# A change to a kernel

A Trainium2 kernel in raw Bass. Each change is traced through the code before it is run; then its result is given, and at the end why.

## The inputs

From the reference program:

~~~python
D_MODEL = 1024
BATCH = 1
SEQ = 1024
DEPTH = 1
DEC_BATCH = 8
DEC_SEQ = 4
PAST_LEN = 8192
PAGE_SIZE = 128
HEAD_DIM = 64
D_A = D_MODEL // 2
N_HEADS_A = D_A // HEAD_DIM
DILATED_PATTERNS = ((128, 1), (512, 4), (2048, 16))
MAX_WINDOW = max(w for w, _ in DILATED_PATTERNS)
BAND_BLOCK = 128
POOL_WINDOWS = (2, 4, 8, 16)
N_POOL_GROUPS = len(POOL_WINDOWS)
D_B = D_MODEL // 4
POOL_GROUP_DIM = D_B // N_POOL_GROUPS
POOL_BUF = max(POOL_WINDOWS) - 1
D_C = D_MODEL // 4
N_HEADS_C = D_C // HEAD_DIM
N_MEM = 256
D_MIX = D_A + D_B + D_C
D_IN = 3 * D_A + D_B + D_C
SPLITS = (D_A, 2 * D_A, 3 * D_A, 3 * D_A + D_B)
N_EXPERT_GROUPS = 4
EXPERTS_PER_GROUP = 8
TOP_K_INNER = 2
D_EXPERT = D_MODEL // 4
DN_ALPHA = (2.0 * DEPTH) ** 0.25
DN_BETA = (8.0 * DEPTH) ** -0.25
LN_EPS = 1e-5
ATTN_SCALE = HEAD_DIM ** -0.5
kernel_name = "hymba_dilated_pool_hmoe_step"
~~~

The reference program's inputs, by name, type and shape:

~~~text
x_prompt: float32 [1, 1024, 1024]
x_sample: float32 [8, 4, 1024]
cache_win_k: float32 [1, 8, 2048, 8, 64]
cache_win_v: float32 [1, 8, 2048, 8, 64]
state_pool: float32 [1, 8, 15, 256]
cache_mem_k: float32 [1, 8, 256, 4, 64]
cache_mem_v: float32 [1, 8, 256, 4, 64]
mem_prompt: float32 [1, 256, 1024]
w_in: float32 [1, 1024, 2048]
w_mem_kv: float32 [1, 1024, 512]
w_pool: float32 [1, 4, 64, 64]
pool_scale: float32 [1, 256]
w_o: float32 [1, 1024, 1024]
ln1_g: float32 [1, 1024]
ln1_b: float32 [1, 1024]
ln2_g: float32 [1, 1024]
ln2_b: float32 [1, 1024]
w_r1: float32 [1, 1024, 4]
b_r1: float32 [1, 4]
w_r2: float32 [1, 4, 1024, 8]
b_r2: float32 [1, 4, 8]
w_gate: float32 [1, 4, 8, 1024, 256]
w_up: float32 [1, 4, 8, 1024, 256]
w_down: float32 [1, 4, 8, 256, 1024]
~~~

## The kernel

This version passes the check below. Parts that the changes do not touch are left out, as marked.

~~~python
from contextlib import ExitStack
import concourse.bass as bass
import numpy as np
from concourse import mybir
F32 = mybir.dt.float32
F32R = mybir.dt.float32r
U32 = mybir.dt.uint32
ALU = mybir.AluOpType
ACT = mybir.ActivationFunctionType
AX = mybir.AxisListType
P = 128
D = 1024
KT = D // P
SEQ = 1024
DB, DT = 8, 4
SMP = DB * DT
TOK = SEQ + SMP
CH = SEQ // P + 1
# ... lines 19 to 21 left out
N_MEM = 256
WB = 2048
PB = 15
# ... lines 25 to 32 left out
FAR = [16 * j + t for j in range((WB - 512) // 16) for t in range(DT)]
# ... lines 34 to 41 left out
NPAIR = 2 * TOK
# ... lines 43 to 49 left out
def shape_constants():
    slopes = 2.0 ** (-8.0 * np.arange(1, HA + 1) / HA)
    p, u = np.arange(P)[:, None], np.arange(SEQ)[None, :]
    dist = p + SEQ - P - u
    table = np.stack([distance_bias(dist) + s * np.maximum(dist, 0) for s in slopes])
    b, h, t = np.meshgrid(np.arange(4), np.arange(HA), np.arange(DT), indexing="ij")
# ... lines 56 to 59 left out
    for g in range(2):
        kb, kt = np.arange(SMP)[None, :] // DT, np.arange(SMP)[None, :] % DT
# ... lines 62 to 72 left out
    small = np.concatenate([np.eye(P), tri, np.ones((P, P)), iota, inv.reshape(P, 34),
                            1.0 + np.arange(P)[:, None] + P * np.arange(CH)[None, :],
                            (np.arange(P)[:, None] + P * np.arange(CH)[None, :] < TOK)], axis=1)
# ... lines 76 to 79 left out
        self.eng, self.sem, self.n = eng, sem, 0
# ... lines 81 to 84 left out
def build(nc, I, O):
    ctx = ExitStack()
    with ctx:
        def sem(name):
            return ctx.enter_context(nc.semaphore(name))
        def overlay(name, off, a, b):
            with ExitStack() as place:
                if off:
                    place.enter_context(nc.sbuf_tensor(name + "_before", [P, off], F32))
                t = place.enter_context(nc.sbuf_tensor(name, [P, a * b], F32R))
            return t[:, :].rearrange("p (a b) -> p a b", a=a)
        XH, XL = overlay("x_high", 27024, KT, TOK), overlay("x_low", 18576, KT, TOK)
# ... lines 97 to 99 left out
        CATH, CATL = overlay("cat_high", 8448, KT, TOK), overlay("cat_low", 18576, KT, TOK)
# ... lines 101 to 107 left out
        PS = ctx.enter_context(nc.psum_tensor("psum", [P, 8 * 512], F32))
        CS = ctx.enter_context(nc.sbuf_tensor("consts", [P, 4 * P + 34 + 2 * CH], F32))
        ST = ctx.enter_context(nc.sbuf_tensor("stats", [P, 420], F32))
        h1_d = nc.dram_tensor("h1_d", [TOK, D], F32, kind="Internal").ap()
        pair_d = nc.dram_tensor("pair_d", [NPAIR, D], F32, kind="Internal").ap()
        def at(off, *dims):
            n = int(np.prod(dims))
            v, = (t[:, off - lo:off - lo + n] for lo, hi, t in arenas if lo <= off and off + n <= hi)
            if len(dims) == 2:
                v = v.rearrange("p (a b) -> p a b", a=dims[0])
            elif len(dims) == 3:
                v = v.rearrange("p (a b c) -> p a b c", a=dims[0], b=dims[1])
            elif len(dims) == 4:
                v = v.rearrange("p (a b c d) -> p a b c d", a=dims[0], b=dims[1], c=dims[2])
            return v
        def bank(n):
            return PS[:, 512 * n:512 * n + 512]
        ident, tri, ones, iota = (CS[:, P * n:P * n + P] for n in range(4))
        pool_inv = CS[:, 4 * P:4 * P + 34].rearrange("p (a b) -> p a b", a=2)
        tok1 = CS[:, 4 * P + 34:4 * P + 34 + CH]
        valid = CS[:, 4 * P + 34 + CH:4 * P + 34 + 2 * CH]
        QT, KTT, QC, UH = at(0, 4, TOK), at(4224, 4, TOK), at(8448, 2, TOK), 16
        V = at(10560, CH, D_A)
        KM, VM = at(15168, 2, N_MEM), at(15680, 2, D_C)
        UP = at(16192, 2, UH + SEQ)
        US = at(16192 + 2 * (UH + SEQ), 2, DB, PB + DT)
        USF = at(16192 + 2 * (UH + SEQ), 2 * DB, PB + DT)
        SS = at(16192, 2, 960)
        CAT = at(18576, KT, TOK)
        PA, PBUF = at(18576 + 6 * TOK, 2, UH + SEQ), at(18576 + 2 * TOK, 2, UH + SEQ)
        XF, WF = at(18576, KT, TOK), [at(35472 + 8192 * s, KT, 512) for s in range(2)]
        MT = at(39568, KT, N_MEM)
        RING = [27024, 27024 + 4096]
        SP = [at(x, 1024) for x in (35472, 36496, 37520, 38544, 41616, 42640)]
        PTB = [at(39568 + 512 * s, 4, P) for s in range(4)]
        PTS = at(18576 + 6 * TOK, 2, 8, P)
        TB = [[at(43664 + 2048 * a + 1024 * b, 1024) for b in range(2)] for a in range(2)]
        QBD = at(47760, 2, 4, 4, 32)
        QBM = at(48784, 2, DB, 32)
        PMS, PTM = at(49296, N_MEM), at(49552, 2, P)
# ... lines 148 to 150 left out
        SA, SBF = at(27024 + 3584, 2, DB, PB + DT), at(31120 + 3584, 2, DB, PB + DT)
# ... lines 152 to 171 left out
        MN, DEN, RD = ST[:, 0:96], ST[:, 96:192], ST[:, 192:288]
# ... lines 173 to 182 left out
        EB = at(35365, BLOCKS).bitcast(U32)
        OPOS, OVAL = at(15872 + 512, 2, CH), at(15872 + 530, 2, CH, 4)
        OLF, OLI = at(16500, 4), at(16504, 2).bitcast(U32)
        OPRE = [at(16510, NE), at(16542, NE)]
        OTMP = at(18576, BLOCKS, NE)
        s_const, s_bias = sem("s_const"), sem("s_bias")
        s_xk = [sem(f"s_xk{k}") for k in range(KT)]
        s_w = [sem(f"s_w{g}") for g in range(5)]
        s_mem, s_state = sem("s_mem"), sem("s_state")
        s_proj, s_hi, s_lo = sem("s_proj"), sem("s_hi"), sem("s_lo")
# ... lines 193 to 206 stand in the diff
        s_std, s_nrm, s_z, s_h1 = sem("s_std"), sem("s_nrm"), sem("s_z"), sem("s_h1")
        s_ht, s_hte, s_rt = sem("s_ht"), sem("s_hte"), sem("s_rt")
        s_h1d = sem("s_h1d")
        s_M, s_rank, s_oh, s_ohx, s_idx = sem("s_M"), sem("s_rank"), sem("s_oh"), sem("s_ohx"), sem("s_idx")
        s_rx, s_ra = sem("s_rx"), sem("s_ra")
        s_gf = [[sem(f"s_gf{i}_{h}") for h in range(2)] for i in range(4)]
        s_wd = [sem(f"s_wd{i}") for i in range(5)]
        s_gx = [sem(f"s_gx{i}") for i in range(5)]
        s_past = sem("s_past")
        s_wh, s_wl = sem("s_wh"), sem("s_wl")
# ... lines 217 to 231 left out
        def row_sum(c):
# ... lines 233 to 235 left out
            return PS[:, 1024 * (j % 4):1024 * (j % 4) + 1024]
# ... lines 237 to 249 left out
        def parts(high, low, *ix):
            return tuple(t[(slice(None),) + ix] for t in (high, low))
        def proj_tile(dest3, grp, col):
            sl = W_SLOT[W_G[grp]]
            return [(d, lambda k, c=col, sl=sl: parts(WH[sl], WL[sl], k, slice(c, c + P)),
                     lambda k, a=a, n=n: parts(XH, XL, k, slice(a, a + n)), W_G[grp], s, P, n)
                    for d, a, n, s in dest3]
        W3 = TOK // 3
        for dest, grp, scale in ((QT, "q", QS), (KTT, "k", 1.0)):
            for m in range(4):
                proj += proj_tile([(dest[:, m, a:a + W3], a, W3, scale) for a in range(0, TOK, W3)], grp, m * P)
        for c in range(CH):
            proj.append((V[0:rows(c), c, :], lambda k, c=c: parts(XH, XL, k, slice(c * P, c * P + rows(c))),
                         lambda k: parts(WH[0], WL[0], k, slice(0, 512)), W_G["v"], 1.0, rows(c), 512))
        for m in range(2):
            proj += proj_tile([(QC[:, m, a:a + W3], a, W3, QS) for a in range(0, TOK, W3)], "u", D_B + m * P)
        for m in range(2):
            proj += proj_tile([(UP[:, m, UH:UH + W3], 0, W3, 1.0), (UP[:, m, UH + W3:UH + 2 * W3], W3, W3, 1.0),
                               ((UP[:, m, UH + 2 * W3:UH + SEQ], US[:, m, :, PB:PB + DT]), 2 * W3, W3, 1.0)], "u", m * P)
        n_x = len(proj)
        for m in range(2):
            proj.append((KM[:, m, :], lambda k, m=m: WF[0][:, k, m * P:m * P + P], lambda k: MT[:, k, :], W_G["m"], 1.0, P, N_MEM))
        for m in range(2):
            proj.append((VM[:, m, :], lambda k, m=m: MT[:, k, m * P:m * P + P], lambda k: WF[0][:, k, 256:512], W_G["m"], 1.0, P, N_MEM))
        NPROJ = len(proj)
        last_of = {g: max(n for n, t in enumerate(proj) if t[3] == g) for g in range(5)}
        def proj_out(n, copy):
            d, _, _, _, _, m, w = proj[n]
            src = bank(n % 8)[0:m, 0:w]
            if isinstance(d, tuple):
                copy(d[0], src[:, 0:w - SMP])
                return copy(d[1], src[:, w - SMP:w].rearrange("p (b t) -> p b t", t=DT))
            return copy(d, src)
# ... lines 283 to 298 left out
        def rest(dve, j):
            _, _, full, high, low = splits[j]
            dve.wait_ge(s_hi, j + 1)
            nc.vector.tensor_tensor(low, full, high.bitcast(F32), ALU.subtract).then_inc(s_lo, 1)
# ... lines 303 to 313 left out
        units = [("w", hp, i) for hp in range(4) for i in range(8)] + [("c", hp, i) for hp in range(2) for i in range(8)]
        NU = len(units)
        items = []
        unit_items = []
        for u, (kind, hp, i) in enumerate(units):
            nb = i + 1 if kind == "w" else 2
# ... lines 320 to 322 left out
        on_act = [units[u][0] == "w" or n % 2 == 1 for n, (u, _, _) in enumerate(items)]
# ... lines 324 to 341 left out
        xnum = {e: n for n, e in enumerate(xlist)}
        xbank = {e: 6 + (u + 1) % 2 for u in range(-1, NU) for e in extra[u]}
        x_before = [sum(len(extra[w]) for w in range(-1, u)) for u in range(NU)]
        ring_user = [e for e in xlist if e[0] in ("ss", "pv", "ms", "mpv")]
        ring_no = {e: n for n, e in enumerate(ring_user)}
        def ring_dmas(e):
            return sum(4 if t < 3 else 1 for t in pv_tiles(e[2])) if e[0] == "pv" else 1
        def pv_tiles(p):
            return range(2 * p, min(2 * p + 2, NVT))
        def ring_ready(eng, e):
            n = ring_no[e]
            eng.wait_ge(s_ring[n % 2], 16 * sum(ring_dmas(f) for f in ring_user[n % 2:n + 1:2]))
        def score_at(u, s):
            return 1024 * s + (512 * (u % 2) if units[u][0] == "c" else 0)
        def load_table(sp, hp):
            if hp >= 2:
                sp.wait_ge(s_min, 2 * 8 * (hp - 1))
            elif hp == 0:
                proj_done(sp, n_x - 1)
            for s in range(2):
                sp.dma_start(TB[hp % 2][s], I["c_table"][2 * hp + s]).then_inc(s_tb[hp % 2], 16)
        def ring_load(n, e):
            off = RING[n % 2]
            if e[0] == "ss":
                return [at(off, 4, 4 * KC)], [I["winkT"][e[1]].rearrange("p a n -> p a n")]
            if e[0] == "pv":
                dst = at(off, 2, 4, 512)
                to, srcs = [], []
                for t in pv_tiles(e[2]):
                    if t < 3:
                        for b in range(4):
                            far = I["cache_win_v"][4 * e[1] + b][0:WB - 512, :].rearrange("(j r) n -> j (r n)", r=16)[:, 0:DT * 512]
                            to.append(dst[:, t % 2, b, :])
                            srcs.append(far[32 * t:32 * t + 32, :].rearrange("j (r n) -> j r n", r=DT))
# ... lines 376 to 380 left out
            if e[0] == "ms":
                return [at(off, 2, DB * N_MEM)], [I["memkT"]]
            return [at(off, DB * 2, D_C)], [I["cache_mem_v"].rearrange("b (t p) n -> p (b t) n", p=P)]
        def load_gu(sp, e, half):
            k = slice(4 * half, 4 * half + 4)
# ... lines 386 to 408 left out
        def _(sp):
# ... lines 410 to 417 left out
            sp.dma_start(USF[:, :, 0:PB], I["stateT"]).then_inc(s_state, 16)
# ... lines 419 to 421 left out
            half = (WB - DT) // 2
            def copy_cache(n):
# ... lines 424 to 426 left out
                sp.dma_start(O["win_" + t + "_s"][b, r * half:(r + 1) * half, :],
                             I["cache_win_" + t][b, DT + r * half:DT + (r + 1) * half, :]).then_inc(s_copy[n % 2], 16)
# ... lines 429 to 432 left out
            for n, e in enumerate(ring_user):
# ... lines 434 to 446 left out
                if n == 1:
                    proj_done(sp, NPROJ - 1)
                    sp.dma_start(O["kT"].rearrange("(m p) n -> p m n", p=P), KTT[:, :, 0:SEQ]).then_inc(s_store, 16)
# ... lines 450 to 452 left out
                    sp.dma_start(O["uT"].rearrange("(m p) n -> p m n", p=P), UP[:, :, UH + SEQ - PB:UH + SEQ]).then_inc(s_store, 16)
                    sp.wait_ge(s_state, 48)
                    sp.dma_start(O["poolT_s"], USF[:, :, DT:DT + PB]).then_inc(s_store, 16)
                    for b in range(DB):
                        sp.dma_start(O["win_v_s"][b, WB - DT:WB, :], V[DT * b:DT * b + DT, CH - 1, :]).then_inc(s_store, 16)
                    sp.wait_ge(s_xe, xnum[("knew",)] + 1)
                    for b in range(DB):
                        sp.dma_start(O["win_k_s"][b, WB - DT:WB, :], KN[DT * b:DT * b + DT, :]).then_inc(s_store, 16)
# ... lines 461 to 536 left out
        def _(pe):
# ... lines 538 to 566 left out
            def scores(u):
                kind, hp, i = units[u]
                if u and units[u - 1][0] == "w":
                    pe.wait_ge(s_min, 2 * u)
                if kind == "c" and units[u - 2][0] == "c":
                    pe.wait_ge(s_exp, 2 * (u - 1))
                width = P * (i + 1) if kind == "w" else N_MEM
                for a in range(0, width, 512):
                    w = min(512, width - a)
                    for s in range(2):
                        h = slice(64 * s, 64 * s + 64)
                        q = (QT if kind == "w" else QC)[h, hp, i * P:i * P + P]
                        k = (KTT if kind == "w" else KM)[h, hp, a:a + w]
                        o = score_at(u, s) + a
                        last = mm(PS[:, o:o + w], q, k, True, True)
                        if a + w == width:
                            last.then_inc(s_S, 1)
            def transposes(n):
# ... lines 585 to 587 left out
                if blocks[0] == 0:
                    pe.wait_ge(s_norm, 2 * u + 2)
                b = bank(4 + n % 2)
                for j, kb in enumerate(blocks):
                    for s in range(2):
                        last = nc.tensor.transpose(b[:, (2 * j + s) * P:(2 * j + s) * P + P], SP[(u % 3) * 2 + s][:, kb * P:kb * P + P], ident)
                last.then_inc(s_T, 1)
            def values(n):
                u, blocks, nb = items[n]
                kind, hp, i = units[u]
# ... lines 598 to 603 left out
                for j, kb in enumerate(blocks):
                    for s in range(2):
                        c = (2 * hp + s) * HD
                        v = (V if kind == "w" else VM)[:, kb, c:c + HD]
                        last = mm(b[64 * s:64 * s + 64, 0:P], v, PTB[n % 4][:, 2 * j + s, :], kb == 0, kb == nb - 1)
                last.then_inc(s_PV, 1)
            def x_step(e, u):
# ... lines 611 to 616 left out
                if e[0] == "knew":
                    for m in range(4):
                        last = nc.tensor.transpose(bx[0:SMP, m * P:m * P + P], KTT[:, m, SEQ:TOK], ident)
                elif e[0] == "pool":
                    pe.wait_ge(s_pool, e[1] // 2 + 1)
                    if e[1] < 4:
                        t, hf = e[1] // 2, e[1] % 2
                        for g in range(2):
                            r = slice(64 * g, 64 * g + 64)
                            last = mm(bx[r, 0:512], WPL2[r, t, :], PA[r, t, UH + 512 * hf:UH + 512 * hf + 512], True, True)
                    else:
                        for t in range(2):
                            for g in range(2):
                                r = slice(64 * g, 64 * g + 64)
                                last = mm(bx[r, t * SMP:t * SMP + SMP], WPL2[r, t, :], SA[r, t, :, PB:PB + DT], True, True)
                elif e[0] == "ss":
# ... lines 633 to 639 stand in the diff
                            last = mm(bx[32 * b:32 * b + 32, 0:KC], QBD[:, g, hp, b, :], kt[:, hp, b, :], hp == 0, hp == 3)
                    if kc == 3:
                        for hp in range(4):
                            for b in range(4):
# ... lines 644 to 650 stand in the diff
                        last = nc.tensor.transpose(bx[0:m, j * P:j * P + P], SS[:, g, t * P:t * P + m], ident)
                elif e[0] == "pv":
                    _, g, p = e
                    ring_ready(pe, e)
                    vt = at(RING[ring_no[e] % 2], 2, 4, 512)
                    for t in pv_tiles(p):
                        for b in range(4):
                            last = mm(bx[32 * b:32 * b + 32, :], PTS[:, g, t, 32 * b:32 * b + 32], vt[:, t % 2, b, :],
                                      t == 2 * p, p < 3 and t == 2 * p + 1)
                    if p == 3:
                        for b in range(4):
                            last = mm(bx[32 * b:32 * b + 32, :], PTS[0:SMP, g, NVT, 32 * b:32 * b + 32], V[0:SMP, CH - 1, :], False, True)
                elif e[0] in ("ot", "mo"):
                    for hp in range(4):
                        last = nc.tensor.transpose(bx[:, hp * P:hp * P + P], OA[:, hp * P:hp * P + P], ident)
                elif e[0] == "ms":
                    ring_ready(pe, e)
                    km = at(RING[ring_no[e] % 2], 2, DB, N_MEM)
                    for j in range(4):
                        for n in range(4):
# ... lines 671 to 677 stand in the diff
                    ring_ready(pe, e)
                    vm = at(RING[ring_no[e] % 2], DB, 2, D_C)
                    for o in range(2):
                        for t in range(2):
                            for j in range(4):
                                last = mm(bx[32 * j:32 * j + 32, D_C * o:D_C * o + D_C], PTM[:, t, 32 * j:32 * j + 32],
                                          vm[:, 2 * j + o, t, :], t == 0, t == 1)
                last.then_inc(s_xp, 1)
            for e in extra[-1]:
                x_step(e, -1)
# ... lines 688 to 700 left out
            def mix(c):
# ... lines 702 to 705 left out
                for n in range(2):
                    o = PS[0:m, 1024 * (c % 2) + 512 * n:1024 * (c % 2) + 512 * n + 512]
# ... lines 708 to 836 left out
        def _(act):
            for j in range(splits_of[1][-1] + 1):
                rounded_part(act, j)
            for n in range(1, NPROJ, 2):
                act.wait_ge(s_proj, n + 1)
                proj_out(n, lambda to, src: nc.scalar.activation(to, src, ACT.Copy, scale=proj[n][4])).then_inc(s_pe_a, 1)
                for j in splits_after(n):
                    rounded_part(act, j)
            def evac(n):
                if on_act[n]:
                    act.wait_ge(s_T, n + 1)
                    transposed_out(act, nc.scalar.copy, n).then_inc(s_Ta, 1)
            def exps(u, s):
                kind, hp, i = units[u]
                w = P * (i + 1) if kind == "w" else N_MEM
                x = 2 * u + s
                act.wait_ge(s_min, x + 1)
                sp = SP[(u % 3) * 2 + s]
                if kind == "c":
                    act.wait_ge(s_T, unit_items[u - 3][-1] + 1)
                src = sp[:, 0:w] if kind == "w" else PS[:, score_at(u, s):score_at(u, s) + w]
                nc.scalar.activation(sp[:, 0:w], src, ACT.Exp, scale=-1.0, bias=MN[:, x:x + 1],
                                     accum_out=DEN[:, x:x + 1]).then_inc(s_exp, 1)
            def x_act(e):
                if e in (("ss", 3), ("ss", 7)):
                    g = e[1] // 4
                    act.wait_ge(s_smin, g + 1)
                    nc.scalar.activation(SS[:, g, 0:NK + SMP], SS[:, g, 0:NK + SMP], ACT.Exp, scale=-1.0,
                                         bias=SMN[:, g:g + 1], accum_out=SDEN[:, g:g + 1]).then_inc(s_sexp, 1)
                if e == ("ms",):
                    act.wait_ge(s_smin, 3)
                    nc.scalar.activation(PMS, bank(xbank[e])[:, 0:N_MEM], ACT.Exp, scale=-1.0,
                                         bias=SMN[:, 2:3], accum_out=SDEN[:, 2:3]).then_inc(s_sexp, 1)
            def o_out(u):
                kind, hp, i = units[u]
                act.wait_ge(s_PV, unit_items[u][-1] + 1)
                if (kind, hp, i) in (("w", 2, 0), ("c", 0, 0)):
                    act.wait_ge(s_xp, xnum[("pool", 4) if kind == "w" else ("pv", 1, 3)] + 1)
                nc.scalar.copy(CAT[:, hp + (0 if kind == "w" else 6), i * P:i * P + P], bank(6 + u % 2)[:, 0:P]).then_inc(s_OB, 1)
            exps(0, 0)
            exps(0, 1)
            for u in range(NU):
# ... lines 879 to 892 left out
                for k in WO_SPLIT_AT.get(u, ()):
                    act.wait_ge(s_wo[k // 4], 16)
                    act.wait_ge(s_S, 2 * 32)
# ... lines 896 to 930 left out
            def weights_rounded(e):
                if e >= 2:
                    act.wait_ge(s_gu, 2 * (e - 1))
                for q in range(4):
                    if q % 2 == 0:
                        act.wait_ge(s_gf[e % 4][q // 2], 16 * (e // 4 + 1))
                    k = slice(2 * q, 2 * q + 2)
# ... lines 938 to 989 left out
        def _(dve):
            step = Steps(dve, s_dve)
            V_ = nc.vector
            step(V_.memset(EPSC, EPS))
            step(V_.memset(UP[:, :, 0:UH], 0.0))
            for j in range(splits_of[1][-1] + 1):
                rest(dve, j)
            for n in range(0, NPROJ, 2):
                dve.wait_ge(s_proj, n + 1)
                proj_out(n, lambda to, src: V_.tensor_scalar(to, src, proj[n][4], None, ALU.mult)).then_inc(s_pe_d, 1)
# ... lines 1000 to 1047 stand in the diff
                        dve.wait_ge(s_T, unit_items[u - 3][-1] + 1)
# ... lines 1049 to 1056 stand in the diff
                    transposed_out(dve, V_.tensor_copy, n).then_inc(s_Td, 1)
            def divided(u, s):
# ... lines 1059 to 1069 stand in the diff
                dve.wait_ge(s_std2, c + 1)
                step(V_.reciprocal(std, std))
                V_.scalar_tensor_tensor(out, r, mu, GB2[0:m, 0, :], ALU.add, ALU.mult).then_inc(s_f1, 1)
                dve.wait_ge(s_f1, c + 1)
                V_.scalar_tensor_tensor(out, out, std, GB2[0:m, 1, :], ALU.mult, ALU.add).then_inc(s_fo, 1)
            def normalise(g, w, p):
                dve.wait_ge(s_sexp, g + 1)
                step(V_.reciprocal(SRD[:, g:g + 1], SDEN[:, g:g + 1]))
                V_.tensor_scalar(p[:, 0:w], p[:, 0:w], SRD[:, g:g + 1], None, ALU.mult).then_inc(s_srd, 1)
            def x_out(e):
                x = xnum[e]
# ... lines 1081 to 1084 left out
                elif e[0] == "pool":
                    if e[1] < 4:
                        t, hf = e[1] // 2, e[1] % 2
                        V_.tensor_scalar(CAT[:, 4 + t, 512 * hf:512 * hf + 512], bx, PSC[:, t:t + 1], None, ALU.mult).then_inc(s_xe, 1)
                    else:
                        step(V_.tensor_scalar(CAT[:, 4, SEQ:TOK], bx[:, 0:SMP], PSC[:, 0:1], None, ALU.mult))
                        V_.tensor_scalar(CAT[:, 5, SEQ:TOK], bx[:, SMP:2 * SMP], PSC[:, 1:2], None, ALU.mult).then_inc(s_xe, 1)
                elif e[0] == "ss":
                    g, kc = e[1] // 4, e[1] % 4
                    if e[1] == 0:
                        dve.wait_ge(s_bias, 16)
                        dve.wait_ge(s_pool, 3)
# ... lines 1097 to 1099 left out
                    else:
# ... lines 1101 to 1103 left out
                        V_.tensor_reduce(SMN[:, g:g + 1], SS[:, g, 0:NK + SMP], AX.X, ALU.min).then_inc(s_smin, 1)
                        pending.append((g, NK + SMP, SS[:, g, :]))
                elif e[0] == "st":
# ... lines 1107 to 1112 left out
                elif e[0] == "pv":
                    if e[2] == 0:
                        V_.tensor_copy(OA, bx).then_inc(s_xe, 1)
                    else:
                        V_.tensor_tensor(OA, OA, bx, ALU.add).then_inc(s_xe, 1)
                elif e[0] == "ot":
                    g = e[1]
                    for hp in range(4):
                        for s in range(2):
                            r = slice(64 * s, 64 * s + 64)
                            last = V_.tensor_copy(CAT[r, hp, SEQ + 16 * g:SEQ + 16 * g + 16].rearrange("p (b t) -> p b t", t=DT),
                                                  bx[r, hp * P:hp * P + P].rearrange("p (b h t) -> p b h t", b=4, t=DT)[:, :, 2 * hp + s, :])
                    last.then_inc(s_xe, 1)
# ... lines 1126 to 1132 stand in the diff
                elif e[0] == "mpv":
                    V_.tensor_copy(OA, bx).then_inc(s_xe, 1)
                else:
                    for o in range(2):
                        for hp in range(2):
                            for s in range(2):
                                r = slice(64 * s, 64 * s + 64)
                                last = V_.tensor_copy(
                                    CAT[r, 6 + hp, SEQ:TOK].rearrange("p (j o t) -> p o j t", o=2, t=DT)[:, o],
                                    bx[r, (2 * o + hp) * P:(2 * o + hp) * P + P].rearrange("p (j o h t) -> p o h j t", j=4, o=2, t=DT)[:, o, 2 * hp + s])
                    last.then_inc(s_xe, 1)
# ... lines 1144 to 1150 left out
                divided(0, s)
            for u in range(NU):
                for e in pending:
                    normalise(*e)
                pending.clear()
                mine = unit_items[u]
                for j, n in enumerate(mine):
                    evac(n)
                    for s in range(2):
                        if u + 2 < NU and j == min(2 * s, len(mine) - 1):
                            mins(u + 2, s)
# ... lines 1162 to 1173 stand in the diff
                    full, high, low = wo_parts(k)
                    dve.wait_ge(s_hi, len(splits) + k + 1)
                    V_.tensor_tensor(low, full, high.bitcast(F32), ALU.subtract).then_inc(s_lo, 1)
            def cat_rest(c):
                full, high, low = cat_parts(c)
                dve.wait_ge(s_hi, len(splits) + KT + c + 1)
                V_.tensor_tensor(low, full, high.bitcast(F32), ALU.subtract).then_inc(s_lo, 1)
            cat_rest(0)
            cat_rest(1)
            def affine(c):
                h = H1[0:rows(c), c, :]
# ... lines 1185 to 1187 left out
                step(V_.tensor_tensor(h, h, GB[0:rows(c), 0, :], ALU.mult))
                V_.tensor_tensor(h, h, GB[0:rows(c), 1, :], ALU.add).then_inc(s_h1, 1)
            for c in range(CH):
# ... lines 1191 to 1195 left out
                step(V_.scalar_tensor_tensor(RB[c % 2][0:m, :], XR[c % 2][0:m, :], ALPHA,
                                             PS[0:m, 1024 * (c % 2):1024 * (c % 2) + 1024], ALU.mult, ALU.add))
# ... lines 1198 to 1202 left out
                step(V_.reciprocal(MV[0:m, c, 2:3], MV[0:m, c, 2:3]))
                V_.scalar_tensor_tensor(MV[0:m, c, 3:4], MV[0:m, c, 0:1], -1.0, MV[0:m, c, 2:3], ALU.mult, ALU.mult).then_inc(s_nrm, 1)
# ... lines 1205 to 1219 left out
            def first_max(out, vals, top, n, scratch):
                down_ = CS[:, 3 * P:3 * P + n].unsqueeze(1).broadcast_to([P, CH, n])
                step(V_.tensor_reduce(top, vals, AX.X, ALU.max))
                step(V_.tensor_tensor(scratch, vals, wide(top, n), ALU.is_equal))
                step(V_.tensor_scalar(out, scratch, -1000.0, 1000.0, ALU.mult, ALU.add))
                step(V_.tensor_tensor(out, out, down_, ALU.add))
                step(V_.tensor_reduce(p1, out, AX.X, ALU.min))
                step(V_.tensor_tensor(out, out, wide(p1, n), ALU.is_equal))
            first_max(g4[0], L1, m1, NG, g4[1])
            step(V_.tensor_tensor(rx1, L1, wide(m1, NG), ALU.subtract))
            dve.sem_inc(s_rx, 1)
            step(V_.tensor_scalar(g4[0], g4[0], 1.0, MASKED, ALU.subtract, ALU.mult))
# ... lines 1232 to 1234 left out
            step(V_.tensor_scalar(RX, RE[0], -2.0 * MASKED, None, ALU.mult))
            step(V_.tensor_tensor(RL, RL, RX, ALU.add))
            first_max(RE[1], RL, v2, NE, RX)
            for k in range(2):
                step(V_.tensor_tensor(RE[k], RE[k], wide(valid, NE), ALU.mult))
# ... lines 1240 to 1244 left out
            dve.sem_inc(s_M, 1)
            step(V_.tensor_tensor(W2, v2, v1, ALU.subtract))
            dve.sem_inc(s_rx, 1)
            dve.wait_ge(s_ra, 1)
            step(V_.tensor_reduce(p1, rx1, AX.X, ALU.add))
            step(V_.reciprocal(p1, p1))
            dve.wait_ge(s_ra, 2)
            step(V_.tensor_scalar(v1, W2, 1.0, None, ALU.add))
            step(V_.reciprocal(v1, v1))
            step(V_.scalar_tensor_tensor(v1, v1, 2.0 / ALPHA, p1, ALU.mult, ALU.mult))
            step(V_.tensor_tensor(v2, v1, W2, ALU.mult))
            for k in range(2):
                step(V_.tensor_tensor(RV[:, k, :, 0:NE], RE[k], wide(tok1, NE), ALU.mult))
                step(V_.scalar_tensor_tensor(RV[:, k, :, NE:2 * NE], RE[k], float(k * TOK), RV[:, k, :, 0:NE], ALU.mult, ALU.add))
                step(V_.tensor_tensor(RV[:, k, :, 2 * NE:3 * NE], RE[k], wide((v1, v2)[k], NE), ALU.mult))
            dve.wait_ge(s_rank, 1)
            for k in range(2):
                step(V_.tensor_tensor(RX, RE[k], bank(0)[:, 0:CH * NE].rearrange("p (c e) -> p c e", c=CH), ALU.mult))
                step(V_.tensor_reduce((r1, r2)[k], RX, AX.X, ALU.add))
            if CAP < P:
                for x in (r1, r2):
                    step(V_.tensor_scalar(m1, x, float(CAP), 1e6, ALU.is_ge, ALU.mult))
# ... lines 1267 to 1274 left out
            step(V_.tensor_reduce(NB[:, 0:1], CNT, AX.X, ALU.max))
# ... lines 1276 to 1278 left out
            step(V_.tensor_scalar(RX[:, 0:2, :].rearrange("p a b -> p (a b)"), IDF[:, 0:2 * NE], 0.0, 1e6, ALU.is_equal, ALU.mult))
            step(V_.scalar_tensor_tensor(IDF[:, 0:2 * NE], IDF[:, 0:2 * NE], -1.0, RX[:, 0:2, :].rearrange("p a b -> p (a b)"), ALU.add, ALU.add))
            step(V_.tensor_copy(IDX[:, 0:2 * NE], IDF[:, 0:2 * NE]))
            dve.sem_inc(s_idx, 1)
            def weights_rest(e):
                for q in range(4):
                    dve.wait_ge(s_wh, 4 * e + q + 1)
                    k = slice(2 * q, 2 * q + 2)
                    V_.tensor_tensor(GUL[e % 4][:, k, :], GUF[e % 4][:, k, :], GUH[e % 2][:, k, :].bitcast(F32), ALU.subtract).then_inc(s_wl, 1)
            def tokens_rest(e):
                for hf in range(2):
                    dve.wait_ge(s_xh, e * 2 + (hf + 1))
                    V_.tensor_tensor(XGL[e % 2][:, 4 * hf:4 * hf + 4, :], bank(hf).rearrange("p (j n) -> p j n", j=4)[:, :, 0:CAP],
                                     XGH[e % 2][:, 4 * hf:4 * hf + 4, :].bitcast(F32), ALU.subtract).then_inc(s_xl, 1)
            def active(e):
# ... lines 1294 to 1296 left out
                V_.tensor_tensor(ACTV[e % 2][0:CAP, :], SIL[e % 2][0:CAP, :], bank(2 + e % 2)[0:CAP, DE:2 * DE], ALU.mult).then_inc(s_av, 1)
            def y_out(e):
# ... lines 1299 to 1301 left out
                for n in range(2):
                    h = slice(512 * n, 512 * n + 512)
                    V_.scalar_tensor_tensor(YS[e % 2][0:CAP, h], bank(4 + n)[0:CAP, :], GS[0:CAP, e:e + 1], XG[e % 5][0:CAP, h],
                                            ALU.mult, ALU.add).then_inc(s_yd, 1)
# ... lines 1306 to 1317 left out
            with overflow(dve):
# ... lines 1319 to 1326 left out
                for j in range(1, -(-TOK // CAP)):
# ... lines 1328 to 1335 left out
                ostep(V_.tensor_reduce(RX[:, 0, 0:BLOCKS] if BLOCKS <= NE else RX.rearrange("p c e -> p (c e)")[:, 0:BLOCKS], OTMP, AX.X, ALU.add))
                ostep(V_.tensor_scalar(EB, RX.rearrange("p c e -> p (c e)")[:, 0:BLOCKS], float(NE - 1), None, ALU.min))
                dve.sem_inc(o_eb, 1)
                dve.sem_inc(o_free, 1)
                ostep(V_.tensor_tensor(OPRE[0], OPRE[1], NB, ALU.subtract))
                for k in range(2):
                    ostep(V_.tensor_tensor(RX, RE[k], OPRE[0].unsqueeze(1).broadcast_to([P, CH, NE]), ALU.mult))
                    ostep(V_.tensor_reduce(m1, RX, AX.X, ALU.add))
                    ostep(V_.tensor_tensor(RX, RE[k], RANK, ALU.mult))
                    ostep(V_.tensor_reduce(p1, RX, AX.X, ALU.add))
                    ostep(V_.scalar_tensor_tensor(OPOS[:, k, :], m1, float(CAP), p1, ALU.mult, ALU.add))
                    ostep(V_.tensor_scalar(p1, p1, float(CAP), -1e6, ALU.is_lt, ALU.mult))
                    ostep(V_.tensor_tensor(OPOS[:, k, :], OPOS[:, k, :], p1, ALU.add))
                    ostep(V_.tensor_tensor(OVAL[:, k, :, 0], tok1, valid, ALU.mult))
                    ostep(V_.scalar_tensor_tensor(OVAL[:, k, :, 1], valid, float(k * TOK), OVAL[:, k, :, 0], ALU.mult, ALU.add))
                    ostep(V_.tensor_tensor(OVAL[:, k, :, 2], (v1, v2)[k], valid, ALU.mult))
                    ostep(V_.memset(OVAL[:, k, :, 3], 0.0))
                per_block = 5
                with dve.Fori(0, BLOCKS) as b:
# ... lines 1355 to 1358 left out
                    bstep(V_.tensor_scalar(OPOS, OPOS, float(CAP), None, ALU.subtract), 1)
# ... lines 1360 to 1365 left out
                    bstep(V_.tensor_scalar(OPRE[0][:, 0:2], OLF[:, 0:2], 0.0, 1e6, ALU.is_equal, ALU.mult), 3)
                    bstep(V_.scalar_tensor_tensor(OPRE[0][:, 0:2], OLF[:, 0:2], -1.0, OPRE[0][:, 0:2], ALU.add, ALU.add), 4)
                    bstep(V_.tensor_copy(OLI, OPRE[0][:, 0:2]), 5)
                    dve.sem_inc(o_idx, 1)
                    dve.wait_ge(o_sil, b + 1)
                    V_.tensor_tensor(AT[0].rearrange("p a n -> p (a n)"), OSIL.rearrange("p a n -> p (a n)"),
                                     bank(2)[:, 256:512], ALU.mult).then_inc(o_at, 1)
                    dve.wait_ge(o_y, b + 1)
                    for n in range(2):
                        h = slice(512 * n, 512 * n + 512)
                        V_.scalar_tensor_tensor(YS[0][:, h], bank(4 + n), OLF[:, 2:3], XG[0][:, h], ALU.mult, ALU.add).then_inc(o_yd, 1)
# ... lines 1377 to 1379 left out
            step(V_.tensor_scalar(GB2[:, 0, :], GB2[:, 0, :], ALPHA / 2, None, ALU.mult))
# ... lines 1381 to 1390 left out
        def _(pool):
            step = Steps(pool, s_pl)
            G = nc.gpsimd
            wv = I["w_in"]
            proj_done(pool, last_of[0])
            G.dma_start(WF[0], wv[2]).then_inc(s_w[2], 16)
            proj_done(pool, last_of[1])
            G.dma_start(WF[1], wv[3]).then_inc(s_w[3], 16)
            proj_done(pool, last_of[2])
            G.dma_start(WF[0], I["w_mem_kv"]).then_inc(s_w[4], 16)
            G.dma_start(MT, I["memT"]).then_inc(s_mem, 16)
            proj_done(pool, n_x - 1)
            pool.wait_ge(s_state, 48)
            pool.wait_ge(s_dve, 2)
            pool.wait_ge(s_const, 16)
            def sums(u, a, b, n, ap):
                step(G.tensor_tensor(ap(a, 0, 1, n), ap(u, 0, 1, n), ap(u, 0, 0, n - 1), ALU.add))
                step(G.tensor_tensor(ap(b, 0, 3, n), ap(a, 0, 3, n), ap(a, 0, 1, n - 2), ALU.add))
                step(G.tensor_tensor(ap(a, 1, 7, n), ap(b, 1, 7, n), ap(b, 1, 3, n - 4), ALU.add))
                step(G.tensor_tensor(ap(b, 1, 15, n), ap(a, 1, 15, n), ap(a, 1, 7, n - 8), ALU.add))
            def prompt_ap(x, t0, lo, hi):
                return x[:, t0:2, lo:hi]
# ... lines 1413 to 1421 stand in the diff
            last.then_inc(s_zero, 1)
            pool.wait_ge(s_zero, 1)
            pool.wait_ge(s_idx, 1)
            pool.wait_ge(s_h1d, 16 * CH)
            def await_(sem_, count):
                pool.wait_ge(sem_, count)
                pool.sem_inc(s_past, 1)
            last_token, last_pair = pool.to_reg(TOK - 1), pool.to_reg(NPAIR - 1)
            def gather(e):
                G.indirect_dma_start(XG[e % 5][0:CAP, :], None, h1_d, bass.IndirectOffsetOnAxis(ap=IDX[0:CAP, e:e + 1], axis=0),
                                     bounds_check=last_token, oob_is_err=False).then_inc(s_gx[e % 5], 16)
            def scatter(e):
                G.indirect_dma_start(pair_d, bass.IndirectOffsetOnAxis(ap=IDX[0:CAP, NE + e:NE + e + 1], axis=0), YS[e % 2][0:CAP, :], None,
# ... lines 1435 to 1438 left out
            for i in range(2, 5):
                last = G.memset(XG[i], 0.0)
# ... lines 1441 to 1451 left out
            with overflow(pool):
                with pool.Fori(0, BLOCKS) as b:
                    await_(o_idx, b + 1)
                    G.indirect_dma_start(XG[0], None, h1_d, bass.IndirectOffsetOnAxis(ap=OLI[:, 0:1], axis=0),
                                         bounds_check=last_token, oob_is_err=False).then_inc(o_g, 16)
                    await_(o_yd, b * 2 + 2)
                    G.indirect_dma_start(pair_d, bass.IndirectOffsetOnAxis(ap=OLI[:, 1:2], axis=0), YS[0], None,
                                         bounds_check=last_pair, oob_is_err=False).then_inc(o_s, 16)
                    pool.wait_ge(o_s, b * 16 + 16)
                    pool.sem_inc(o_free, 1)
            with pool.Else():
                pool.nop()
_OUT = {"y": (TOK, D), "kT": (D_A, SEQ), "v": (SEQ, D_A), "uT": (D_B, PB), "kmT": (D_C, N_MEM), "vm": (N_MEM, D_C),
        "win_k_s": (DB, WB, D_A), "win_v_s": (DB, WB, D_A), "poolT_s": (P, 2 * DB, PB)}
def laid_out(i):
    a = {n: np.asarray(v) for n, v in i.items()}
    x = np.concatenate([a["x_prompt"].reshape(SEQ, D), a["x_sample"].reshape(SMP, D)])
    wk = a["cache_win_k"][0][:, ROWS].reshape(2, 4, 4, KC, 4, 2, HD)
    wk = wk.transpose(0, 3 - 1, 5, 6, 4, 1, 3).reshape(8, P, 4, 4 * KC)
    mk = a["cache_mem_k"][0].reshape(DB, N_MEM, 2, 2, HD).transpose(3, 4, 2, 0, 1).reshape(P, 2, DB * N_MEM)
    out = {
        "x": x, "xT": x.T, "memT": a["mem_prompt"][0].T.reshape(KT, P, N_MEM).transpose(1, 0, 2), "stateT": a["state_pool"][0].transpose(2, 0, 1).reshape(2, P, DB, PB).transpose(1, 0, 2, 3).reshape(P, 2 * DB, PB),
        "winkT": wk, "memkT": mk,
        "cache_win_k": a["cache_win_k"].reshape(DB, WB, D_A), "cache_win_v": a["cache_win_v"].reshape(DB, WB, D_A),
        "cache_mem_v": a["cache_mem_v"].reshape(DB, N_MEM, D_C),
# ... lines 1477 to 1485 left out
def results(r):
    y = r["y"]
    heads = lambda t, n: t.reshape(1, 1, -1, n, HD)
    return (y[:SEQ].reshape(1, SEQ, D), y[SEQ:].reshape(DB, DT, D),
            heads(np.ascontiguousarray(r["kT"].T), HA), heads(r["v"], HA),
            np.ascontiguousarray(r["uT"].T).reshape(1, 1, PB, D_B),
            heads(np.ascontiguousarray(r["kmT"].T), HC), heads(r["vm"], HC),
            r["win_k_s"].reshape(1, DB, WB, HA, HD), r["win_v_s"].reshape(1, DB, WB, HA, HD),
            np.ascontiguousarray(r["poolT_s"].reshape(P, 2, DB, PB).transpose(2, 3, 1, 0)).reshape(1, DB, PB, D_B))
def kernel(**inputs):
# ... lines 1496 to 1499 left out
    ins = {n: nc.dram_tensor(n, a.shape, F32, kind="ExternalInput").ap() for n, a in arrays.items()}
    outs = {n: nc.dram_tensor("out_" + n, s, F32, kind="ExternalOutput").ap() for n, s in _OUT.items()}
# ... lines 1502 to 1504 left out
~~~

## The check

Each version is built for the chip and then run in the instruction-level simulator with its race detector on. The run must end, and the outputs must be finite and agree with the reference within bounds. A version can fail by a data race, a semaphore race, a deadlock, NaN or inf, wrong values, a read of memory that it has not written, or a refusal by the build. The simulator fills memory that was never written with NaN and refuses most reads of bytes that still belong to an earlier tile.

## Change 1, to the kernel above

~~~diff
--- before.py
+++ after.py
@@ -193,14 +193,14 @@
         s_pe_d, s_pe_a = sem("s_pe_d"), sem("s_pe_a")
         s_copy = [sem(f"s_copy{i}") for i in range(2)]
         s_store = sem("s_store")
-        s_sum, s_pool = sem("s_sum"), sem("s_pool")
+        s_pool = sem("s_pool")
         s_tb = [sem(f"s_tb{i}") for i in range(2)]
         s_ring = [sem(f"s_ring{i}") for i in range(2)]
         s_S, s_min, s_exp = sem("s_S"), sem("s_min"), sem("s_exp")
         s_rd, s_norm = sem("s_rd"), sem("s_norm")
         s_T, s_Td, s_Ta, s_PV, s_OB = sem("s_T"), sem("s_Td"), sem("s_Ta"), sem("s_PV"), sem("s_OB")
         s_xp, s_xe, s_sexp, s_smin, s_srd = sem("s_xp"), sem("s_xe"), sem("s_sexp"), sem("s_smin"), sem("s_srd")
-        s_dve, s_pl = sem("s_dve"), sem("s_pl")
+        s_dve, s_pl, s_qb = sem("s_dve"), sem("s_pl"), sem("s_qb")
         s_wo = [sem(f"s_wo{i}") for i in range(2)]
         s_gb, s_mix, s_r = sem("s_gb"), sem("s_mix"), sem("s_r")
         s_x = [sem(f"s_x{i}") for i in range(2)]
@@ -633,7 +633,7 @@
                     g, kc = e[1] // 4, e[1] % 4
                     ring_ready(pe, e)
                     if e[1] == 0:
-                        pe.wait_ge(s_srd, 1)
+                        pe.wait_ge(s_qb, 1)
                     kt = at(RING[ring_no[e] % 2], 4, 4, KC)
                     for hp in range(4):
                         for b in range(4):
@@ -644,7 +644,7 @@
                                 last = mm(bx[32 * b:32 * b + 32, KC:KC + SMP], QBD[:, g, hp, b, :], KTT[:, hp, SEQ:TOK], hp == 0, hp == 3)
                 elif e[0] == "st":
                     _, g, hf = e
-                    pe.wait_ge(s_srd, 2 + g)
+                    pe.wait_ge(s_srd, 1 + g)
                     for j in range(4):
                         t = 4 * hf + j
                         m = P if t < NVT else SMP
@@ -671,7 +671,7 @@
                             hp, b = n // 2, 2 * j + n % 2
                             last = mm(bx[32 * j:32 * j + 32, 0:N_MEM], QBM[:, hp, b, :], km[:, hp, b, :], n == 0, n == 3)
                 elif e[0] == "mt":
-                    pe.wait_ge(s_srd, 4)
+                    pe.wait_ge(s_srd, 3)
                     for t in range(2):
                         last = nc.tensor.transpose(bx[:, t * P:t * P + P], PMS[:, t * P:t * P + P], ident)
                 else:
@@ -1000,48 +1000,12 @@
                 for j in splits_after(n):
                     rest(dve, j)
             proj_done(dve, NPROJ - 1)
-            def pool_differences(t):
-                dve.wait_ge(s_sum, 1)
-                for g in range(2):
-                    r = slice(64 * g, 64 * g + 64)
-                    src = (PA, PBUF)[g]
-                    step(V_.tensor_tensor(PA[r, t, UH:UH + 16], src[r, t, UH:UH + 16], pool_inv[r, t, 0:16], ALU.mult))
-                    step(V_.tensor_tensor(PA[r, t, UH:UH + 16], PA[r, t, UH:UH + 16], UP[r, t, UH:UH + 16], ALU.subtract))
-                    last = V_.scalar_tensor_tensor(PA[r, t, UH + 16:UH + SEQ], src[r, t, UH + 16:UH + SEQ], pool_inv[r, t, 16:17],
-                                                   UP[r, t, UH + 16:UH + SEQ], ALU.mult, ALU.subtract)
-                last.then_inc(s_pool, 1)
-                if t == 0:
-                    return
-                dve.wait_ge(s_sum, 2)
-                for t in range(2):
-                    for g in range(2):
-                        r = slice(64 * g, 64 * g + 64)
-                        src = (SA, SBF)[g]
-                        last = V_.scalar_tensor_tensor(SA[r, t, :, PB:PB + DT], src[r, t, :, PB:PB + DT], pool_inv[r, t, 16:17],
-                                                       US[r, t, :, PB:PB + DT], ALU.mult, ALU.subtract)
-                last.then_inc(s_pool, 1)
-            def sample_queries():
-                step(V_.memset(at(47760, 1536), 0.0))
-                for g in range(2):
-                    for hp in range(4):
-                        for s in range(2):
-                            r = slice(64 * s, 64 * s + 64)
-                            last = V_.tensor_copy(QBD[r, g, hp, :, (2 * hp + s) * DT:(2 * hp + s) * DT + DT],
-                                                  QT[r, hp, SEQ + 16 * g:SEQ + 16 * g + 16].rearrange("p (b t) -> p b t", t=DT))
-                for hp in range(2):
-                    for s in range(2):
-                        for o in range(2):
-                            r = slice(64 * s, 64 * s + 64)
-                            c = o * 16 + (2 * hp + s) * DT
-                            last = V_.tensor_copy(QBM[r, hp, :, c:c + DT].rearrange("p (b o) t -> p b o t", o=2)[:, :, o, :],
-                                                  QC[r, hp, SEQ:TOK].rearrange("p (b o t) -> p b o t", o=2, t=DT)[:, :, o, :])
-                last.then_inc(s_srd, 1)
             def mins(u, s):
                 kind, hp, i = units[u]
                 x = 2 * u + s
-                dve.wait_ge(s_S, x + 1)
                 ps = PS[:, score_at(u, s):]
                 if kind == "w":
+                    dve.wait_ge(s_S, x + 1)
                     if i == 0:
                         dve.wait_ge(s_tb[hp % 2], 32 * (hp // 2 + 1))
                     if u >= 3 and s == 0:
@@ -1049,8 +1013,10 @@
                     w = P * (i + 1)
                     V_.tensor_tensor_reduce(SP[(u % 3) * 2 + s][:, 0:w], ps[:, 0:w], TB[hp % 2][s][:, SEQ - w:SEQ],
                                             1.0, 3e38, ALU.add, ALU.min, MN[:, x:x + 1]).then_inc(s_min, 1)
-                else:
-                    V_.tensor_reduce(MN[:, x:x + 1], ps[:, 0:N_MEM], AX.X, ALU.min).then_inc(s_min, 1)
+                elif s:
+                    dve.wait_ge(s_S, x + 1)
+                    both = PS[:, 0:2048].rearrange("p (a n) -> p a n", a=2)[:, :, 512 * (u % 2):512 * (u % 2) + N_MEM]
+                    V_.tensor_reduce(MN[:, x - 1:x + 1], both, AX.X, ALU.min).then_inc(s_min, 2)
             def evac(n):
                 if not on_act[n]:
                     dve.wait_ge(s_T, n + 1)
@@ -1059,11 +1025,15 @@
                 kind, hp, i = units[u]
                 w = P * (i + 1) if kind == "w" else N_MEM
                 x = 2 * u + s
-                p = SP[(u % 3) * 2 + s][:, 0:w]
+                if kind == "c" and s == 0:
+                    return
+                first = x if kind == "w" else x - 1
                 dve.wait_ge(s_exp, x + 1)
-                V_.reciprocal(RD[:, x:x + 1], DEN[:, x:x + 1]).then_inc(s_rd, 1)
+                V_.reciprocal(RD[:, first:x + 1], DEN[:, first:x + 1]).then_inc(s_rd, x + 1 - first)
                 dve.wait_ge(s_rd, x + 1)
-                V_.tensor_scalar(p, p, RD[:, x:x + 1], None, ALU.mult).then_inc(s_norm, 1)
+                for y in range(first, x + 1):
+                    p = SP[(u % 3) * 2 + y % 2][:, 0:w]
+                    V_.tensor_scalar(p, p, RD[:, y:y + 1], None, ALU.mult).then_inc(s_norm, 1)
             def normalised(c):
                 m = rows(c)
                 r, out, mu, std = row_sum(c)[0:m, :], RF[c][0:m, :], MV2[0:m, c, 0:1], MV2[0:m, c, 2:3]
@@ -1126,7 +1096,7 @@
                 elif e[0] == "ms":
                     V_.tensor_reduce(SMN[:, 2:3], bx[:, 0:N_MEM], AX.X, ALU.min).then_inc(s_smin, 1)
                     normalise(2, N_MEM, PMS)
-                    dve.wait_ge(s_srd, 4)
+                    dve.wait_ge(s_srd, 3)
                     dve.sem_inc(s_xe, 1)
                 elif e[0] == "mt":
                     V_.tensor_copy(PTM.rearrange("p a b -> p (a b)"), bx[:, 0:2 * P]).then_inc(s_xe, 1)
@@ -1162,12 +1132,6 @@
                     for s in range(2):
                         if u + 1 < NU and j == min(2 * s + 1, len(mine) - 1):
                             divided(u + 1, s)
-                if u == 2:
-                    sample_queries()
-                if u == 3:
-                    pool_differences(0)
-                if u == 4:
-                    pool_differences(1)
                 for e in extra[u]:
                     x_out(e)
                 for k in WO_SPLIT_AT.get(u, ()):
@@ -1413,9 +1377,38 @@
             def sample_ap(x, t0, lo, hi):
                 return x[:, t0, :, lo:hi] if t0 else x[:, :, :, lo:hi]
             sums(UP, PA, PBUF, UH + SEQ, prompt_ap)
-            pool.sem_inc(s_sum, 1)
             sums(US, SA, SBF, PB + DT, sample_ap)
-            pool.sem_inc(s_sum, 1)
+            for t in range(2):
+                for g in range(2):
+                    r = slice(64 * g, 64 * g + 64)
+                    src = (PA, PBUF)[g]
+                    step(G.tensor_tensor(PA[r, t, UH:UH + 16], src[r, t, UH:UH + 16], pool_inv[r, t, 0:16], ALU.mult))
+                    step(G.tensor_tensor(PA[r, t, UH:UH + 16], PA[r, t, UH:UH + 16], UP[r, t, UH:UH + 16], ALU.subtract))
+                    last = G.scalar_tensor_tensor(PA[r, t, UH + 16:UH + SEQ], src[r, t, UH + 16:UH + SEQ], pool_inv[r, t, 16:17],
+                                                  UP[r, t, UH + 16:UH + SEQ], ALU.mult, ALU.subtract)
+                last.then_inc(s_pool, 1)
+            for t in range(2):
+                for g in range(2):
+                    r = slice(64 * g, 64 * g + 64)
+                    src = (SA, SBF)[g]
+                    last = G.scalar_tensor_tensor(SA[r, t, :, PB:PB + DT], src[r, t, :, PB:PB + DT], pool_inv[r, t, 16:17],
+                                                  US[r, t, :, PB:PB + DT], ALU.mult, ALU.subtract)
+            last.then_inc(s_pool, 1)
+            step(G.memset(at(47760, 1536), 0.0))
+            for g in range(2):
+                for hp in range(4):
+                    for s in range(2):
+                        r = slice(64 * s, 64 * s + 64)
+                        G.tensor_copy(QBD[r, g, hp, :, (2 * hp + s) * DT:(2 * hp + s) * DT + DT],
+                                      QT[r, hp, SEQ + 16 * g:SEQ + 16 * g + 16].rearrange("p (b t) -> p b t", t=DT))
+            for hp in range(2):
+                for s in range(2):
+                    for h in range(2):
+                        r = slice(64 * s, 64 * s + 64)
+                        c = h * 16 + (2 * hp + s) * DT
+                        last = G.tensor_copy(QBM[r, hp, :, c:c + DT].rearrange("p (b o) t -> p b o t", o=2)[:, :, h, :],
+                                             QC[r, hp, SEQ:TOK].rearrange("p (b o t) -> p b o t", o=2, t=DT)[:, :, h, :])
+            last.then_inc(s_qb, 1)
             pool.wait_ge(s_mix, CH)
             for sl in range(2):
                 last = G.memset(XG[sl], 0.0)
~~~

### Trace

1. The hunks in order.
 - Semaphores: `s_sum` goes, `s_qb` arrives, so the number of names is unchanged.
 - PE `ss`: the wait for e[1] == 0 becomes `s_qb` 1.
 - PE `st`: `s_srd` 1 + g.
 - PE `mt`: `s_srd` 3.
 - DVE: `pool_differences` and `sample_queries` are removed.
 - `mins`: "c" units reduce both halves at once into MN[:, x-1:x+1], with `s_min` +2.
 - `divided`: "c" units take one reciprocal over two columns, with `s_rd` +2, then two scalings.
 - `x_out` `ms`: waits `s_srd` 3.
 - The DVE loop loses its calls at u == 2, 3 and 4.
 - Pool: the differences (PA, SA) and the query blocks (QBD, QBM) are built there, with `s_pool` and `s_qb`.

2. `s_srd` counts. Formerly `sample_queries` gave 1 and `normalise(0)`, `normalise(1)`, `normalise(2)` gave 2, 3, 4. Now only the normalisations count, giving 1, 2, 3. `st` with g = 0 waits 1, with g = 1 waits 2; `mt` and `ms` wait 3. All four printed waits drop by exactly one. `s_qb` has one increment and one wait. These counts close.

3. `s_pool` counts. The Pool code increments once for t = 0, once for t = 1 and once for the sample part, so it reaches 3. `pe.wait_ge(s_pool, e[1] // 2 + 1)` asks 1, 1, 2, 2, 3 for e[1] = 0 to 4, and `ss` asks 3. The order is the same as the removed DVE order.

4. Does the last Pool increment cover both partition halves? For each t, g = 0 works on partitions 0-63 and g = 1 on 64-127, and only g = 1's final instruction carries the increment. The Trainium skill's GPSIMD page says that each core starts N+1 only after its own share of N, and that completion needs all eight cores, idle ones included. Cores 0-3 must therefore have passed g = 0's share before the g = 1 instruction completes. The same holds for `last` of the SA loop and of the QBM loop. Covered.

5. Pool-to-Pool dependencies. `sums` runs through `step`, whose increments and waits are in `Steps`; its body is left out. The PA columns UH:UH+16 are written by one `step` and updated by another. The unstepped `scalar_tensor_tensor` touches columns UH+16 and up, which are disjoint. Its source was finished by `sums`. SA is updated in place element by element, and for g = 1 it is written from SBF. The memset of 1536 words at 47760 is stepped, and it ends at 49296: QBD is 2*4*4*32 = 1024 and QBM is 2*8*32 = 512. The copies after it write disjoint column blocks. No reader meets an unfinished Pool write here.

6. Are the Pool inputs ready? QT, QC, UP and the sample tail of US come from projections before n_x, under `proj_done(pool, n_x - 1)`. The 15 state columns are under `s_state` 48, the zero columns of UP under `s_dve` 2 (the second DVE step), and `pool_inv` under `s_const` 16. All these waits precede `sums`, so each operand is written first.

7. The memset at 47760 now runs after n_x - 1 instead of after NPROJ - 1. Could the memory projections still use those words? They read WF[0] (35472-39568) and MT (39568-41616), and write KM and VM (15168-16192). WF[1] ends at 47760 and the TB tables also end there. WH and WL are left out, but their printed consumers are the x projections, all below n_x. PMS starts at 49296. No printed user collides.

8. Reuse of what Pool reads. PBUF lies in CAT rows 2 and 3; `o_out` at ("w", 2, 0) waits for `s_xp` of ("pool", 4), and that PE step waited `s_pool` 3. SS lies over UP, and its first write waits `s_pool` 3. SA and SBF sit 3584 words into the ring slots; a `pv` load can cover them. The sync queue's ring waits are left out, but a `pv` step follows `ss` steps, whose PE work follows ("pool", 4) if `xlist` keeps that order; its body is left out too. The removed DVE wait on `s_sum` is subsumed by `s_pool` 3, since Pool raises it after `sums`. QT and QC reads finish before `s_qb`, which PE waits at ("ss", 0).

9. Values. The differences use the same operators and operand order: src * inv - UP. In the QBM copies `h` replaces `o` with c = h*16 + (2*hp+s)*DT, giving c = 0 to 28, within 32. For g = 1, hp = 3, s = 1, QBD columns are 28 to 32 and QT columns SEQ+16 to SEQ+32 = TOK. Correct.

10. Legality on Pool. All operands are in SBUF: PA, PBUF, SA, SBF, UP, US, QT, QC, QBD, QBM and CS. None is in PSUM, which Pool cannot reach. `tensor_tensor`, `memset` and `tensor_copy` are named for that engine. `scalar_tensor_tensor` with a [64, 1] pointer scalar on Pool is a new pairing; the Trainium skill does not say whether it is supported. Both inputs and the scalar start on the same partition (0 or 64). This stays the main open risk.

11. `mins` for "c". u = 32: x = 65 for s = 1, `s_S` must reach 66, and the view takes columns 0-255 of banks 0 and 2. u = 33: columns 512-767 and 1536-1791, banks 1 and 3. These match `score_at`. The result [P, 2] lands in MN[:, 64:66]. `s_min` goes 64 to 66, so `exps(32, 0)` at 65 and `exps(32, 1)` at 66 both pass. At u = 47, MN[:, 94:96] is filled and `s_min` is 96. PE meanwhile writes the other parity's banks; `scores(34)` waits `s_exp` 66, meaning both exps of 32, which follow the reduction. No bank is shared.

12. Increments of two. The Trainium skill's quick reference states compute semaphores step by 1, and here a DVE instruction adds 2. Whether the builder enforces that as a limit is not shown. As counting, all printed `s_min` and `s_rd` waits are greater-or-equal tests with one producer engine, so no target is skipped.

13. `divided` for "c". At s = 0 it returns. At s = 1, u = 32: `s_exp` 66, reciprocal of DEN[:, 64:66], `s_rd` from 64 to 66, wait 66, then y = 64 and 65 scale SP slots 0 and 1 of u % 3, and `s_norm` gets two. Transposes of u wait 2u + 2 = 66. Both DEN columns exist, since ACT orders exps through `s_exp`.

14. Could the delayed s = 0 half deadlock? At u = 30, `mins(32, 1)` sits at j = 2, and exps(32, .) is needed for `divided(32, 1)` at u = 31. For "c" iterations, `mins(u+2, 1)` precedes `divided(u+1, 1)`; it needs scores(u+2), which need `s_exp` 2(u+1), that is exps of u, already consumed by `divided(u, 1)` in the earlier iteration. No printed wait uses the s = 0 half alone except `exps(u, 0)`, which the joint reduction satisfies. Besides its own steps, Pool's new work waits only on projections, loads and the second DVE step (`s_dve` 2), so PE waiting on `s_qb` or `s_pool` cannot close a cycle.

15. Weighing: counts, banks and orders close on the printed lines. The riskiest new access is Pool's writing of QBD and PA for PE, closed by `pe.wait_ge(s_qb, 1)` and the `s_pool` waits. Remaining doubt is a build refusal over Pool's `scalar_tensor_tensor` or the increment of 2, then an unseen wait. The forecast is a pass.

Verdict before the run: it passes the check (chance of passing: 69 in 100).

### Result

The version was refused by the build.

~~~text
ValueError: I-9537: Engine Pool is invalid for TensorScalarPtr instruction. Must be DVE. A scalar_tensor_tensor runs only on the Vector engine (DVE), and the compiler refuses the program. Use nc.vector.scalar_tensor_tensor
  line 1495, in kernel: build(nc, ins, outs)
  line 1354, in build: @block.gpsimd
  line 1387, in _: last = G.scalar_tensor_tensor(PA[r, t, UH + 16:UH + SEQ], src[r, t, UH + 16:UH + SEQ], pool_inv[r, t, 16:17],
~~~

## Trying a fix

Step 10 left this open. I-9537 refuses line 1387, Pool's `G.scalar_tensor_tensor` on PA, as TensorScalarPtr, which must be DVE; lines 1495 and 1354 only lead there. SA's call repeats the slip. Both need a stepped `tensor_tensor` product with broadcast `pool_inv`, then a subtraction.

~~~diff
--- before.py
+++ after.py
@@ -1385,6 +1385,8 @@
                     step(G.tensor_tensor(PA[r, t, UH:UH + 16], src[r, t, UH:UH + 16], pool_inv[r, t, 0:16], ALU.mult))
                     step(G.tensor_tensor(PA[r, t, UH:UH + 16], PA[r, t, UH:UH + 16], UP[r, t, UH:UH + 16], ALU.subtract))
-                    last = G.scalar_tensor_tensor(PA[r, t, UH + 16:UH + SEQ], src[r, t, UH + 16:UH + SEQ], pool_inv[r, t, 16:17],
-                                                  UP[r, t, UH + 16:UH + SEQ], ALU.mult, ALU.subtract)
+                    step(G.tensor_tensor(PA[r, t, UH + 16:UH + SEQ], src[r, t, UH + 16:UH + SEQ],
+                                         pool_inv[r, t, 16:17].broadcast_to([64, SEQ - 16]), ALU.mult))
+                    last = G.tensor_tensor(PA[r, t, UH + 16:UH + SEQ], PA[r, t, UH + 16:UH + SEQ],
+                                           UP[r, t, UH + 16:UH + SEQ], ALU.subtract)
                 last.then_inc(s_pool, 1)
             for t in range(2):
@@ -1392,6 +1394,8 @@
                     r = slice(64 * g, 64 * g + 64)
                     src = (SA, SBF)[g]
-                    last = G.scalar_tensor_tensor(SA[r, t, :, PB:PB + DT], src[r, t, :, PB:PB + DT], pool_inv[r, t, 16:17],
-                                                  US[r, t, :, PB:PB + DT], ALU.mult, ALU.subtract)
+                    step(G.tensor_tensor(SA[r, t, :, PB:PB + DT], src[r, t, :, PB:PB + DT],
+                                         pool_inv[r, t, 16:17].unsqueeze(1).broadcast_to([64, DB, DT]), ALU.mult))
+                    last = G.tensor_tensor(SA[r, t, :, PB:PB + DT], SA[r, t, :, PB:PB + DT],
+                                           US[r, t, :, PB:PB + DT], ALU.subtract)
             last.then_inc(s_pool, 1)
             step(G.memset(at(47760, 1536), 0.0))
~~~

Only `tensor_tensor`, already used on Pool, remains in the differences. Each product is stepped before its subtraction, the values stay src * inv - UP or US, and `s_pool` still reaches 3. New risks are the shape handling of the broadcast and eight more `s_pl` counts, should a left-out line wait on that semaphore. The refusal may also have hidden a fault in the joint reduction or its increment of 2. A pass is likelier than not. Chance of passing: 77 in 100.

The patched version failed with a data race.

~~~text
RaceCondition: Serialization hazard (Pool instruction with Q7 core 0 writing SBUF partitions 64-79 then Pool instruction with Q7 core 4 writing SBUF partitions 64-79): the earlier instruction is Pool instruction #41 and engine Pool is only synchronized with Pool instructions through #40 when the current instruction issues; two Q7 cores both reading, or both writing, the same 16 SBUF partitions at the same time can corrupt data and hang the Pool engine (seen on trn2 hardware). Make the Pool engine wait for the earlier instruction's completion before it issues the current one.
Earlier instruction:
I-9572 :  PL TensorTensor wait:S[s_pl]>=24 out=[dt.float32@back_set+1601191:[[24960, 64], [19, 8], [1, 4]]] in=[dt.float32@back_set+1601191:[[24960, 64], [19, 8], [1, 4]], dt.float32@front_set+1207303:[[18576, 64], [19, 8], [1, 4]]] op=AluOpType.subtract  update:S[s_pool]++1
Current instruction:
[cut]
~~~

### A second try, on top of the first

The refusal is gone and another fault that it hid shows. The earlier instruction, #41 (I-9572), is SA's last subtraction: start partition 64, 64 partitions, `s_pool` update. With cores counted from that start, core 0 writes 64-79. The current instruction's text is cut; the code puts `step(G.memset(at(47760, 1536), 0.0))` next, over all 128 partitions, where core 4 writes 64-79. Pool has waited `s_pl` 24, through #40 only, since `last` is unstepped. The change set this off by putting half-height work before a full-height memset on Pool. Pool must wait for `s_pool` 3 there. The last QBM copy has the same shape before the XG memsets, with only the indirect `s_mix` wait between, so `s_qb` 1 is waited too. Half-height calls among themselves keep one core per partition.

~~~diff
--- before.py
+++ after.py
@@ -1399,4 +1399,5 @@
                                            US[r, t, :, PB:PB + DT], ALU.subtract)
             last.then_inc(s_pool, 1)
+            pool.wait_ge(s_pool, 3)
             step(G.memset(at(47760, 1536), 0.0))
             for g in range(2):
@@ -1414,4 +1415,5 @@
                                              QC[r, hp, SEQ:TOK].rearrange("p (b o t) -> p b o t", o=2, t=DT)[:, :, h, :])
             last.then_inc(s_qb, 1)
+            pool.wait_ge(s_qb, 1)
             pool.wait_ge(s_mix, CH)
             for sl in range(2):
~~~

`s_pool` gets exactly three increments, all from Pool before the new wait, and the third completes only after #41, so the memset then starts behind it. The wait on `s_qb` 1 is met by the copy before it. Neither wait depends on another engine, so no cycle arises, and no count changes. What remains is a fault further on, such as the joint reduction, its increment of 2 or an order in left-out lines. Chance of passing: 82 in 100.

The patched version passed the check.

The run confirms that the refusal and the partition overlap are gone; it was simulated, not run on a chip. The patch cures the faults and keeps the change. It gives up overlap of the memset with the last SA subtraction. The `s_qb` wait was not tested alone. It may be needless: PE waits for `s_qb` 1 at ("ss", 0), so if the left-out lines raise `s_mix` only after that step, the wait on `s_mix` already orders the XG memsets behind the last QBM copy.

## Why change 1 failed

The refusal follows from the rule in the message: a `scalar_tensor_tensor` runs only on the Vector engine. Before the change that arithmetic stood in `pool_differences` as `V_.scalar_tensor_tensor`, on the engine that the rule allows.

The second fault rests on another rule. In a Pool compute instruction the Q7 cores are counted from the start partition of the operand, so an instruction that starts at partition 64 and one that starts at 0 can give the same 16 partitions to two different cores. Two cores that both read, or both write, the same 16 partitions at the same time can corrupt data and hang the engine, as the message says. The Trainium skill's GPSIMD page says that consecutive Pool instructions are not a barrier between cores, so it takes a wait for completion or an explicit drain to keep the two apart. Before the change both the half-height subtractions and the memset at 47760 ran on the Vector engine, which has no such cores. The unstepped SA operation was already followed by that memset in the failing version; the refusal came first.

On a chip. The build refuses this version, so no program exists and nothing reaches a chip.

The trace in hindsight. Step 10 left the deciding point of the refusal open, called it "the main open risk", and the forecast of step 15 still became a pass. The printed code held a hint: in the kernel before the change each printed `scalar_tensor_tensor` is issued through `V_`, while the printed Pool code uses `tensor_tensor`, `memset` and DMAs. That hint does not state the rule; the message does.

Step 5 asked whether a reader meets an unfinished Pool write. Its byte ranges were disjoint, but the second fault goes by partitions and cores, not by bytes, and the step did not compare the start partition of the last SA operation with that of the memset. The conclusion of step 4, that the last increment covers both halves, holds: both halves start on core 0, and each core takes its instructions in order.

The joint reduction of step 11 and the increment of two of step 12 both stood in the patched version, which passed.

To carry over. When a change moves vector work from DVE to Pool, check each instruction kind for Pool separately: here `scalar_tensor_tensor` was refused, while `tensor_tensor` was accepted. Then compare the start partitions of Pool instructions that can be in flight together: where they differ so that two cores both read, or both write, the same 16 partitions, the later one needs a wait for the earlier one's completion or an explicit drain, even if their bytes are disjoint.
